# A change to a kernel

A Trainium2 kernel in Tile. Each change is traced through the code before it is run; then its result is given, and at the end why.

## The inputs

From the reference program:

~~~python
D_MODEL = 2048
BATCH = 1
SEQ = 256
DEPTH = 2
GRID_W = 64
HEAD_DIM = 128
MIX_WIDTH = D_MODEL
EPS = 1e-6
A_WIDTH = MIX_WIDTH // 2
A_GROUPS = 8
A_GROUP_DIM = A_WIDTH // A_GROUPS
CHUNK = 128
B_WIDTH = MIX_WIDTH - A_WIDTH
HYENA_ORDER = 2
HYENA_EMB = 33
HYENA_BANDS = (HYENA_EMB - 1) // 2
HYENA_FFN = 64
HYENA_TARGET = 1e-2
HYENA_FAST = 0.3
HYENA_SLOW = 1.5
AB_IN = 2 * A_WIDTH + (HYENA_ORDER + 1) * B_WIDTH
C_WIDTH = MIX_WIDTH // 2
C_HEADS = C_WIDTH // HEAD_DIM
NA_KH = 8
NA_KW = 16
D_WIDTH = MIX_WIDTH - C_WIDTH
D_HEADS = 8
D_HALF = D_WIDTH // (2 * D_HEADS)
Q_BLOCK = 128
ROPE_THETA = 10000.0
CD_IN = 3 * C_WIDTH + 3 * D_WIDTH
D_FF = 256 * ((8 * D_MODEL // 3 + 255) // 256)
N_EVEN = (DEPTH + 1) // 2
N_ODD = DEPTH // 2
kernel_name = 'hybrid_gmlp_hyena_natten_diffattn_encoder'
_first_inputs = setup_inputs
~~~

The reference program's inputs, by name, type and shape:

~~~text
x: float32 [1, 256, 2048]
norm_mix: float32 [2, 2048]
norm_ffn: float32 [2, 2048]
w_out: float32 [2, 2048, 2048]
ffn_up: float32 [2, 2048, 11264]
ffn_conv_w: float32 [2, 3, 11264]
ffn_conv_b: float32 [2, 11264]
ffn_down: float32 [2, 5632, 2048]
final_norm: float32 [2048]
ab_w_in: float32 [1, 2048, 5120]
a_vnorm: float32 [1, 1024]
a_ws: float32 [1, 8, 128, 128]
a_bs: float32 [1, 8, 128]
b_conv_w: float32 [1, 3, 3072]
b_conv_b: float32 [1, 3072]
b_filt_w1: float32 [1, 33, 64]
b_filt_b1: float32 [1, 64]
b_filt_w2: float32 [1, 64, 64]
b_filt_b2: float32 [1, 64]
b_filt_w3: float32 [1, 64, 4096]
b_filt_freq: float32 [1, 2, 64]
b_skip: float32 [1, 2, 1024]
cd_w_in: float32 [1, 2048, 6144]
c_rpb: float32 [1, 8, 15, 31]
d_lambda: float32 [1, 4, 64]
d_subln: float32 [1, 128]
~~~

## The kernel

This version passes the check below.

~~~python
import math
from collections import deque
from contextlib import ExitStack
import numpy as np
import concourse.bass as bass
import concourse.tile as tile
from concourse import mybir
from concourse.masks import make_identity
from concourse._compat import with_exitstack
F32 = mybir.dt.float32
BF16 = mybir.dt.bfloat16
F32R = mybir.dt.float32r
AF = mybir.ActivationFunctionType
ALU = mybir.AluOpType
AX = mybir.AxisListType
PSUM = bass.MemoryType.PSUM
P = 128
T = 256
NT = 2
D = 2048
NB = 512
KT = D // P
FF = 5632
EPS = 1e-6
AW = 1024
HALF = 512
MAGIC = 12582912.0
TWO_PI = 2.0 * math.pi
C1 = 6.28125
C2 = float(np.float32(TWO_PI - C1) - np.float32(0))
C2 = float((np.float32(C2).view(np.int32) & np.int32(-4096)).view(np.float32))
C3 = TWO_PI - C1 - C2
PI_LIM = 3.1415925
LAM_INIT = 0.8 - 0.6 * math.exp(-0.3 * 1)
FFN_HALVES = [(0, 6), (6, 11)]
OUT_PARTS = [(0, 12), (12, 4)]
N_RAW = 4
N_SPLIT = 4
CK = 2
LEAD_DMA = 6
LEAD_SPLIT = 2
LC_WAIT = 3
def bc(ap, pos, n):
    u = ap.unsqueeze(pos)
    shape = list(u.shape)
    shape[pos] = n
    return u.to_broadcast(shape)
@with_exitstack
def trunk(ctx: ExitStack, tc: tile.TileContext, A, out, dbg=None):
    nc = tc.nc
    ACT, DVE, PE, POOL = nc.scalar, nc.vector, nc.tensor, nc.gpsimd
    cp = ctx.enter_context(tc.tile_pool(name="cp", bufs=1))
    wp = ctx.enter_context(tc.tile_pool(name="wp", bufs=1))
    ep = ctx.enter_context(tc.tile_pool(name="ep", bufs=1))
    ps = ctx.enter_context(tc.tile_pool(name="ps", bufs=1, space=PSUM))
    uid = [0]
    def nm(s):
        uid[0] += 1
        return f"{s}{uid[0]}"
    def acc_tile():
        return ps.tile([P, NB], F32, tag="acc", name=nm("acc"), bufs=4)
    def tp_tile():
        return ps.tile([P, NB], F32, tag="tp", name=nm("tp"), bufs=4)
    def dump(key, ap):
        if dbg is not None and key in dbg:
            nc.gpsimd.dma_start(dbg[key], ap)
    chunks = []
    def plan(w, k0, nk, c0):
        for k in range(k0, k0 + nk, CK):
            chunks.append((w, k, c0))
    def plan_block(w, c0):
        plan(w, 0, KT, c0)
    w_in = [A["ab_w_in"], A["cd_w_in"]]
    IN0 = [AW, AW + NB, 0, NB]
    for h in range(2):
        IN0 += [2048 + s * 1024 + h * HALF for s in range(3)]
    IN1 = []
    for base in (0, 3072):
        for g in range(2):
            IN1 += [base + s * 1024 + g * NB for s in (2, 0, 1)]
    for layer, cols in enumerate((IN0, IN1)):
        for c0 in cols:
            plan_block(w_in[layer], c0)
        for k0, nk in OUT_PARTS:
            for n in range(4):
                plan(A["w_out"][layer], k0, nk, n * NB)
        for b0, b1 in FFN_HALVES:
            for b in range(b0, b1):
                plan_block(A["ffn_up"][layer], b * NB)
                plan_block(A["ffn_up"][layer], FF + b * NB)
            for n in range(4):
                plan(A["ffn_down"][layer], 4 * b0, 4 * (b1 - b0), n * NB)
    raws, splits = {}, {}
    st = {"dma": 0, "split": 0, "use": 0}
    def issue_dma(i):
        w, k, c0 = chunks[i]
        r = wp.tile([P, CK, NB], F32, tag="raw", name=nm("raw"), bufs=N_RAW)
        nc.sync.dma_start(
            r, w[k * P:(k + CK) * P, c0:c0 + NB].rearrange("(k p) c -> p k c", p=P))
        raws[i] = r
    def issue_split(i):
        r = raws.pop(i)
        wh = wp.tile([P, CK, NB], F32R, tag="wh", name=nm("wh"), bufs=N_SPLIT)
        wl = wp.tile([P, CK, NB], F32R, tag="wl", name=nm("wl"), bufs=N_SPLIT)
        ACT.copy(wh, r)
        DVE.tensor_tensor(wl, r, wh.bitcast(F32), ALU.subtract)
        splits[i] = (wh, wl)
    def feed(i):
        with tc.high_priority():
            while st["dma"] < min(len(chunks), i + LEAD_DMA):
                issue_dma(st["dma"])
                st["dma"] += 1
            while st["split"] < min(len(chunks), i + LEAD_SPLIT):
                issue_split(st["split"])
                st["split"] += 1
    soon, later = deque(), deque()
    BLOCKED = object()
    def step(q):
        for task in list(q):
            try:
                if next(task) is not BLOCKED:
                    return
            except StopIteration:
                q.remove(task)
                return
    def between():
        if soon:
            for _ in range(len(soon)):
                step(soon)
        elif later:
            step(later)
    def settle(upto=None):
        while soon:
            step(soon)
        while later and (upto is None or upto in later):
            step(later)
    def gemm(xs, w, k0, c0):
        accs = [acc_tile() for _ in range(NT)]
        n = len(xs)
        for j in range(0, n, CK):
            i = st["use"]
            st["use"] += 1
            feed(i)
            assert chunks[i][1:] == (k0 + j, c0), (chunks[i], k0, j, c0)
            wh, wl = splits.pop(i)
            for q in range(CK):
                xh, xl = xs[j + q]()
                for t in range(NT):
                    ts_ = slice(t * P, (t + 1) * P)
                    first, last = j + q == 0, j + q == n - 1
                    PE.matmul(accs[t], lhsT=xh[:, ts_], rhs=wh[:, q], start=first, stop=False)
                    PE.matmul(accs[t], lhsT=xh[:, ts_], rhs=wl[:, q], start=False, stop=False)
                    mm = PE.matmul(accs[t], lhsT=xl[:, ts_], rhs=wh[:, q], start=False, stop=last)
            with tc.issue_after(mm.ins):
                if j + CK < n:
                    between()
                elif later:
                    step(later)
        return accs
    class Parts:
        def __init__(self, h, l):
            self.h, self.l, self.done = h, l, set()
        def tile(self, k):
            def get():
                assert k in self.done, k
                return self.h[:, k], self.l[:, k]
            return get
        def tiles(self, n):
            return [self.tile(k) for k in range(n)]
        def wrote(self, k, n=1):
            self.done.update(range(k, k + n))
    def mm3(o, ah, al, bh, bl, start, stop):
        PE.matmul(o, lhsT=ah, rhs=bh, start=start, stop=False)
        PE.matmul(o, lhsT=ah, rhs=bl, start=False, stop=False)
        PE.matmul(o, lhsT=al, rhs=bh, start=False, stop=stop)
    def split_to(hi, lo, src):
        ACT.copy(hi, src)
        DVE.tensor_tensor(lo, src, hi.bitcast(F32), ALU.subtract)
    x_sb = cp.tile([P, NT, D], F32, tag="x", name="x_sb")
    def load_x(n):
        nc.sync.dma_start(
            x_sb[:, :, n * NB:(n + 1) * NB],
            A["x"][:, n * NB:(n + 1) * NB].rearrange("(t p) c -> p t c", p=P))
    gains = cp.tile([P, 4, KT], F32, tag="gains", name="gains")
    with tc.high_priority():
        nc.sync.dma_start(gains, A["gains"])
        for n in range(4):
            load_x(n)
            if n < 2:
                for _ in range(2):
                    issue_dma(st["dma"])
                    st["dma"] += 1
    ident = cp.tile([P, P], F32, tag="ident", name="ident")
    make_identity(nc, ident)
    nhalf = cp.tile([P, 16], F32, tag="nhalf", name="nhalf")
    POOL.memset(nhalf, -0.5)
    ones = cp.tile([P, 1], F32, tag="ones", name="ones")
    POOL.memset(ones, 1.0)
    hth = cp.tile([P, KT, T], F32R, tag="hth", name="hth")
    htl = cp.tile([P, KT, T], F32R, tag="htl", name="htl")
    def rsqrt_to(dst, ssq, n, width):
        m = ep.tile([P, width], F32, tag="rsq", name=nm("rsq"), bufs=2)
        DVE.tensor_scalar(m, ssq, 1.0 / n, EPS, op0=ALU.mult, op1=ALU.add)
        POOL.tensor_tensor(dst, m, nhalf[:, :width], ALU.pow)
    def e_tile():
        return ep.tile([P, NB], F32, tag="e", name=nm("e"), bufs=3)
    def junk_tile():
        return ep.tile([P, NB], BF16, tag="junk", name=nm("junk"), bufs=1)
    class Norm:
        def __init__(self, gi):
            self.gi = gi
            self.ss = ep.tile([P, NT, 4], F32, tag="ss", name=nm("ss"), bufs=2)
            self.h = Parts(hth, htl)
        def squares(self, n):
            for t in range(NT):
                ACT.activation(junk_tile(), x_sb[:, t, n * NB:(n + 1) * NB], AF.Square,
                               accum_out=self.ss[:, t, n:n + 1])
        def turn(self, n):
            for j in range(2):
                tp = tp_tile().rearrange("p (k t) -> p k t", k=2)
                for q in range(2):
                    kt = 4 * n + 2 * j + q
                    for t in range(NT):
                        PE.transpose(tp[:, q, t * P:(t + 1) * P],
                                     x_sb[:, t, kt * P:(kt + 1) * P], ident)
                for q in range(2):
                    kt = 4 * n + 2 * j + q
                    g = gains[:, self.gi, kt:kt + 1]
                    self.last = ACT.activation(hth[:, kt], tp[:, q], AF.Copy, scale=g)
                    DVE.scalar_tensor_tensor(htl[:, kt], tp[:, q], g, hth[:, kt].bitcast(F32),
                                             op0=ALU.mult, op1=ALU.subtract)
                    self.h.wrote(kt)
        def turn_soon(self, n):
            def run():
                self.turn(n)
                yield
            soon.append(run())
        def finish(self):
            s = ep.tile([P, NT], F32, tag="ssum", name=nm("ssum"), bufs=2)
            DVE.tensor_reduce(s, self.ss, AX.X, ALU.add)
            self.rs = ep.tile([P, NT], F32, tag="rs", name=nm("rs"), bufs=2)
            rsqrt_to(self.rs, s, D, NT)
    def add_residual(accs, n):
        for t in range(NT):
            xs = x_sb[:, t, n * NB:(n + 1) * NB]
            DVE.tensor_tensor(xs, accs[t], xs, ALU.add)
    def evac(accs, rs):
        es = []
        for t in range(NT):
            e = e_tile()
            ACT.activation(e, accs[t], AF.Copy, scale=rs[:, t:t + 1])
            es.append(e)
        return es
    def transposed(es):
        tps = []
        for j in range(2):
            tp = tp_tile().rearrange("p (k t) -> p k t", k=2)
            for q in range(2):
                f = 2 * j + q
                for t in range(NT):
                    PE.transpose(tp[:, q, t * P:(t + 1) * P], es[t][:, f * P:(f + 1) * P], ident)
            tps.append(tp)
        return tps
    def dwconv(es, cw, base, dst):
        tps = transposed(es)
        for f in range(4):
            tp = tps[f // 2][:, f % 2]
            w = cw[:, base + f]
            d = dst[:, f]
            ACT.activation(d, tp, AF.Identity, bias=w[:, 3:4], scale=w[:, 1:2])
            DVE.scalar_tensor_tensor(d[:, 1:T], tp[:, 0:T - 1], w[:, 0:1], d[:, 1:T],
                                     op0=ALU.mult, op1=ALU.add)
            DVE.scalar_tensor_tensor(d[:, 0:T - 1], tp[:, 1:T], w[:, 2:3], d[:, 0:T - 1],
                                     op0=ALU.mult, op1=ALU.add)
    def out_proj(layer, mix, waits, norm):
        for part, (k0, nk) in enumerate(OUT_PARTS):
            settle(waits[part])
            xs = [mix[k // 4].tile(k % 4) for k in range(k0, k0 + nk)]
            for n in range(4):
                accs = gemm(xs, A["w_out"][layer], k0, n * NB)
                add_residual(accs, n)
                if part == 1:
                    norm.squares(n)
                    norm.turn_soon(n)
    def ffn(layer, pre, norm, each):
        with tc.tile_pool(name=f"ffn{layer}", bufs=1) as fp:
            g = Parts(fp.tile([P, 24, T], F32R, tag="gth", name=nm("gth")),
                      fp.tile([P, 24, T], F32R, tag="gtl", name=nm("gtl")))
            cw = fp.tile([P, 2 * FF // P, 4], F32, tag="cw", name=nm("cw"))
            nc.gpsimd.dma_start(cw, A["ffn_conv"][layer])
            pair = []
            def glu(es, s, c0, k):
                d = fp.tile([P, 4, T], F32, tag=f"cv{s}", name=nm("cv"), bufs=2)
                dwconv(es, cw, c0 // P, d)
                pair.append(d)
                if s == 0:
                    ACT.activation(d, d, AF.Silu)
                else:
                    gt, vt = pair
                    pair.clear()
                    DVE.tensor_tensor(gt, gt, vt, ALU.mult)
                    split_to(g.h[:, k:k + 4], g.l[:, k:k + 4], gt)
                    g.wrote(k, 4)
                yield
            for part, (b0, b1) in enumerate(FFN_HALVES):
                g.done.clear()
                for b in range(b0, b1):
                    for s in range(2):
                        c0 = s * FF + b * NB
                        accs = gemm(pre.h.tiles(KT), A["ffn_up"][layer], 0, c0)
                        if part == 0 and b == 0 and s == 0:
                            pre.finish()
                        soon.append(glu(evac(accs, pre.rs), s, c0, 4 * (b - b0)))
                for n in range(4):
                    accs = gemm(g.tiles(4 * (b1 - b0)), A["ffn_down"][layer], 4 * b0, n * NB)
                    add_residual(accs, n)
                    if part == 1:
                        norm.squares(n)
                        each(n)
            settle()
    def layer0(pre, norm):
        with ExitStack() as es_:
            mp = es_.enter_context(tc.tile_pool(name="mix0", bufs=1))
            def mt(shape, tag, dt=F32, bufs=1):
                return mp.tile(shape, dt, tag=tag, name=nm(tag), bufs=bufs)
            def mix_tile(i):
                return Parts(mt([P, 4, T], f"mh{i}", F32R), mt([P, 4, T], f"ml{i}", F32R))
            mix = [mix_tile(i) for i in range(3)]
            w_in = A["ab_w_in"]
            fsm = mt([P, 4], "fsm")
            nc.scalar.dma_start(fsm, A["filt_small"])
            w1 = mt([33, 64], "w1")
            nc.scalar.dma_start(w1, A["b_filt_w1"])
            w2 = mt([64, P], "w2")
            nc.scalar.dma_start(w2, A["filt_w2"])
            zt = mt([33, T], "ko")
            nc.scalar.dma_start(zt, A["filt_z"])
            fh = mt([P, 4, P], "fh", F32R)
            fl = mt([P, 4, P], "fl", F32R)
            gh = mt([P, 4, T], "gh", F32R)
            gl = mt([P, 4, T], "gl", F32R)
            for tl, key in ((fh, "dft_f_hi"), (fl, "dft_f_lo"), (gh, "dft_g_hi"), (gl, "dft_g_lo")):
                nc.gpsimd.dma_start(tl, A[key])
            hcw = mt([P, 24, 4], "hcw")
            nc.gpsimd.dma_start(hcw, A["hy_conv"])
            skip = mt([P, 2, 8], "skip")
            nc.gpsimd.dma_start(skip, A["hy_skip"])
            avg = mt([P, AW], "w")
            nc.gpsimd.dma_start(avg, A["a_vnorm"].partition_broadcast(P))
            wst = mt([P, 8, P], "tm")
            nc.gpsimd.dma_start(wst, A["a_wst"])
            bst = mt([P, 8], "bst")
            nc.gpsimd.dma_start(bst, A["a_bst"])
            CQ = 256
            hs = mt([P, T], "hs")
            hd = mt([P, T], "hd")
            def filt_mlp():
                h = zt
                for i, w in enumerate((w1, w2)):
                    r = P if i else 64
                    pt = tp_tile()[:r, :T]
                    PE.matmul(pt, lhsT=w, rhs=h, start=True, stop=True)
                    a = mt([r, T], "uv")
                    DVE.tensor_scalar(a, pt, fsm[:r, i:i + 1], fsm[:r, 2 + i:3 + i],
                                      op0=ALU.add, op1=ALU.mult)
                    m = mt([r, T], "zh")
                    DVE.tensor_scalar(m, a, 1.0 / TWO_PI, MAGIC, op0=ALU.mult, op1=ALU.add)
                    DVE.tensor_scalar(m, m, MAGIC, None, op0=ALU.subtract)
                    for c in (C1, C2, C3):
                        DVE.scalar_tensor_tensor(a, m, -c, a, op0=ALU.mult, op1=ALU.add)
                    DVE.tensor_scalar(a, a, PI_LIM, -PI_LIM, op0=ALU.min, op1=ALU.max)
                    h = hs if i else mt([64, T], "zl")
                    ACT.activation(h, a, AF.Sin)
                    yield
                    yield
                DVE.memset(hs[64:, 0:1], 0.0)
                DVE.tensor_scalar(hd[:64], hs[:64], -1.0, None, op0=ALU.mult)
                DVE.tensor_copy(hd[64:], hs[64:])
            def forward(ah, al, per):
                pe, po = (tp_tile().rearrange("p (j c) -> p j c", j=2) for _ in range(2))
                for p, o in ((1, po), (0, pe)):
                    for r in range(2):
                        i = (p, r) if per else (p,)
                        mm3(o[:, r], fh[:, 2 * p + r], fl[:, 2 * p + r],
                            ah[(slice(None),) + i], al[(slice(None),) + i], True, True)
                return pe, po
            def butterfly(pe, po, dst):
                t = mt([P, 2, CQ], "ko")
                ACT.copy(t, po)
                DVE.tensor_tensor(dst[:, 0], pe, t, ALU.add)
                DVE.tensor_tensor(dst[:, 1], pe, t, ALU.subtract)
            def filt_unit(half, order, kq, rn):
                for pc in range(2):
                    c0 = half * HALF + pc * CQ
                    win = mt([P, 2, CQ], "uh")
                    nc.scalar.dma_start(win, A["decay"][:, :, c0:c0 + CQ])
                    w3 = mt([P, CQ], "ul")
                    nc.scalar.dma_start(w3, A["filt_w3"][:, order, c0:c0 + CQ])
                    sd = mt([P, 2, 2, CQ], "uv")
                    sdh = mt([P, 2, 2, CQ], "zh", F32R)
                    sdl = mt([P, 2, 2, CQ], "zl", F32R)
                    ha = mt([P, CQ], "ha")
                    has = []
                    for p in range(2):
                        pt = tp_tile().rearrange("p (j c) -> p j c", j=2)
                        for j, h in enumerate((hs, hd)):
                            PE.matmul(pt[:, j], lhsT=h[:, p * P:(p + 1) * P], rhs=w3,
                                      start=True, stop=True)
                        DVE.tensor_tensor(sd[:, p], pt, bc(win[:, p], 1, 2), ALU.mult)
                        split_to(sdh[:, p], sdl[:, p], sd[:, p])
                        ab = mt([P, 2, CQ], "ko")
                        ACT.activation(ab, sd[:, p], AF.Abs)
                        has.append(ab[:, 0] if p else ha)
                        DVE.tensor_tensor(has[p], ab[:, 0], ab[:, 1], ALU.max)
                    yield
                    yield
                    pn = tp_tile()
                    for q in range(2):
                        for p in range(2):
                            PE.matmul(pn[:, q:q + 1], lhsT=has[p][:, q * P:(q + 1) * P], rhs=ones,
                                      start=p == 0, stop=p == 1)
                    nrm = mt([P, 2], "nrm")
                    DVE.tensor_scalar(nrm, pn[:, :2], 256.0, None, op0=ALU.mult)
                    DVE.reciprocal(rn[:, 2 * pc:2 * pc + 2], nrm)
                    pe, po = forward(sdh, sdl, True)
                    butterfly(pe, po, kq[pc])
                    yield
            def long_conv(half, order, u, kq, rn, dst):
                def back(pc, wh, wl):
                    py = tp_tile().rearrange("p (q s) -> p q s", q=2)
                    for q in range(2):
                        cs = slice(q * P, (q + 1) * P)
                        for i, r in ((0, 0), (1, 0), (0, 1), (1, 1)):
                            mm3(py[:, q], wh[:, i, r, cs], wl[:, i, r, cs],
                                gh[:, 2 * i + r], gl[:, 2 * i + r], i + r == 0, i + r == 2)
                        f = 2 * pc + q
                        ACT.activation(dst[:, f], u[:, f], AF.Copy,
                                       scale=skip[:, order, 4 * half + f:4 * half + f + 1])
                        dv = dst[:, f].rearrange("p (s two) -> p two s", two=2)
                        DVE.scalar_tensor_tensor(dv, py[:, q].rearrange("p (two s) -> p two s", two=2), rn[:, f:f + 1], dv,
                                                 op0=ALU.mult, op1=ALU.add)
                for pc in range(2):
                    uh = mt([P, 2, CQ], "uh", F32R)
                    ul = mt([P, 2, CQ], "ul", F32R)
                    tu = tp_tile().rearrange("p (j c) -> p j c", j=2)
                    for q in range(2):
                        uv_ = u[:, 2 * pc + q].rearrange("p (s two) -> p two s", two=2)
                        for p in range(2):
                            PE.transpose(tu[:, p, q * P:(q + 1) * P], uv_[:, p], ident)
                    split_to(uh, ul, tu)
                    yield
                    pe, po = forward(uh, ul, False)
                    uv = mt([P, 2, 2, CQ], "uv")
                    butterfly(pe, po, uv)
                    k = kq[pc]
                    w = mt([P, 2, 2, CQ], "w")
                    tm = mt([P, 2, 2, CQ], "tm")
                    DVE.tensor_tensor(tm, k, uv, ALU.mult)
                    DVE.tensor_tensor(w[:, :, 0], tm[:, :, 0], tm[:, :, 1], ALU.add)
                    DVE.tensor_tensor(tm[:, :, 0], k[:, :, 0], uv[:, :, 1], ALU.mult)
                    DVE.tensor_tensor(tm[:, :, 1], k[:, :, 1], uv[:, :, 0], ALU.mult)
                    DVE.tensor_tensor(w[:, :, 1], tm[:, :, 0], tm[:, :, 1], ALU.subtract)
                    wh = mt([P, 2, 2, CQ], "zh", F32R)
                    wl = mt([P, 2, 2, CQ], "zl", F32R)
                    split_to(wh, wl, w)
                    for _ in range(LC_WAIT):
                        yield
                    back(pc, wh, wl)
                    yield
            def spatial(n, gu, gv):
                for j in range(2):
                    sp = tp_tile().rearrange("p (g t c) -> p g t c", g=2, t=2)
                    for q in range(2):
                        g = 2 * j + q
                        PE.matmul(sp[:, q], lhsT=wst[:, 4 * n + g],
                                  rhs=gv[:, :, g * P:(g + 1) * P], start=True, stop=True)
                        us = gu[:, :, g * P:(g + 1) * P]
                        DVE.scalar_tensor_tensor(us, sp[:, q], bst[:, 4 * n + g:4 * n + g + 1], us,
                                                 op0=ALU.add, op1=ALU.mult)
                yield
                yield
                for j, tp in enumerate(transposed([gu[:, t] for t in range(NT)])):
                    split_to(mix[n].h[:, 2 * j:2 * j + 2], mix[n].l[:, 2 * j:2 * j + 2], tp)
                mix[n].wrote(0, 4)
                yield
            later.append(filt_mlp())
            kqs, rns = {}, {}
            def filt(half, order, tags):
                kq = [mt([P, 2, 2, CQ], tg) for tg in tags]
                rn = mt([P, 4], f"rn{half}{order}")
                kqs[half, order], rns[half, order] = kq, rn
                yield from filt_unit(half, order, kq, rn)
            later.append(filt(0, 0, ("ka0", "ka1")))
            later.append(filt(0, 1, ("kb0", "kb1")))
            later.append(filt(1, 0, ("mh3", "ml3")))
            gvs = []
            ssv = mt([P, NT, 2], "ssv")
            for n in range(2):
                accs = gemm(pre.h.tiles(KT), w_in, 0, AW + n * NB)
                if n == 0:
                    pre.finish()
                gv = mt([P, NT, NB], ("cx0", "cx1")[n])
                for t in range(NT):
                    ACT.activation(gv[:, t], accs[t], AF.Gelu, scale=pre.rs[:, t:t + 1])
                    ACT.activation(junk_tile(), gv[:, t], AF.Square, accum_out=ssv[:, t, n:n + 1])
                gvs.append(gv)
            sv = mt([P, NT], "sv")
            DVE.tensor_reduce(sv, ssv, AX.X, ALU.add)
            rsv = mt([P, NT], "rsv")
            rsqrt_to(rsv, sv, AW, NT)
            for n in range(2):
                for t in range(NT):
                    DVE.scalar_tensor_tensor(gvs[n][:, t], gvs[n][:, t], rsv[:, t:t + 1],
                                             avg[:, n * NB:(n + 1) * NB],
                                             op0=ALU.mult, op1=ALU.mult)
            for n in range(2):
                accs = gemm(pre.h.tiles(KT), w_in, 0, n * NB)
                gu = mt([P, NT, NB], "cx2")
                for t in range(NT):
                    ACT.activation(gu[:, t], accs[t], AF.Gelu, scale=pre.rs[:, t:t + 1])
                later.appendleft(spatial(n, gu, gvs[n]))
            mix.append(None)
            def conv_task(es, s, half, cx):
                d = mt([P, 4, T], f"cx{s}")
                dwconv(es, hcw, s * 8 + half * 4, d)
                cx[("u", 0) if s == 0 else s] = d
                yield
            def filt_late(half, order, tags):
                while (0, 0) not in convolved:
                    yield BLOCKED
                yield from filt(half, order, tags)
            def order_task(half, order, cx):
                while ("u", order) not in cx:
                    yield BLOCKED
                u = cx["u", order]
                yield from long_conv(half, order, u, kqs[half, order], rns[half, order], u)
                convolved.add((half, order))
                while order + 1 not in cx:
                    yield BLOCKED
                d = cx[order + 1]
                DVE.tensor_tensor(d, d, u, ALU.mult)
                if order == 0:
                    cx["u", 1] = d
                else:
                    if half == 1:
                        mix[3] = mix_tile(3)
                    m = mix[2 + half]
                    split_to(m.h, m.l, d)
                    m.wrote(0, 4)
                yield
            cxs = [{}, {}]
            convolved = set()
            mark = order_task(0, 1, cxs[0])
            later.append(order_task(0, 0, cxs[0]))
            later.append(filt_late(1, 1, ("ka0", "ka1")))
            later.append(mark)
            later.append(order_task(1, 0, cxs[1]))
            later.append(order_task(1, 1, cxs[1]))
            for half in range(2):
                for s in range(3):
                    accs = gemm(pre.h.tiles(KT), w_in, 0, 2048 + s * 1024 + half * HALF)
                    soon.append(conv_task(evac(accs, pre.rs), s, half, cxs[half]))
            out_proj(0, mix, (mark, None), norm)
    def layer1(pre, norm):
        with ExitStack() as es_:
            mp = es_.enter_context(tc.tile_pool(name="mix1", bufs=1))
            def mt(shape, tag, dt=F32, bufs=1):
                return mp.tile(shape, dt, tag=tag, name=nm(tag), bufs=bufs)
            mix = [Parts(mt([P, 4, T], f"mh{i}", F32R), mt([P, 4, T], f"ml{i}", F32R))
                   for i in range(4)]
            w_in = A["cd_w_in"]
            rope = mt([P, NT, 2, 64], "rope")
            nc.gpsimd.dma_start(rope, A["rope"])
            sub = mt([P, 1], "sub")
            nc.gpsimd.dma_start(sub, A["d_subln"].rearrange("(p o) -> p o", o=1))
            subs = mt([P, 1], "subs")
            DVE.tensor_scalar(subs, sub, 1.0 - LAM_INIT, None, op0=ALU.mult)
            lp = mt([P, 2, 2, 64], "lp")
            nc.gpsimd.dma_start(lp, A["d_lambda"].partition_broadcast(P))
            lpr = mt([P, 2, 64], "lpr")
            DVE.tensor_tensor(lpr, lp[:, :, 0], lp[:, :, 1], ALU.mult)
            le = mt([P, 2], "le")
            DVE.tensor_reduce(le, lpr, AX.X, ALU.add)
            ACT.activation(le, le, AF.Exp)
            lam = mt([P, 1], "lam")
            DVE.tensor_tensor(lam, le[:, 0:1], le[:, 1:2], ALU.subtract)
            DVE.tensor_scalar(lam, lam, LAM_INIT, None, op0=ALU.add)
            def pv_split(src):
                tp = tp_tile().rearrange("p (k t) -> p k t", k=2)
                for kt in range(2):
                    for t in range(NT):
                        PE.transpose(tp[:, kt, t * P:(t + 1) * P],
                                     src[:, t, kt * P:(kt + 1) * P], ident)
                ph = mt([P, 2, T], "ph", F32R)
                pl = mt([P, 2, T], "pl", F32R)
                split_to(ph, pl, tp)
                return ph, pl
            def split_v(accs):
                vh = mt([P, NT, NB], "vh", F32R, 2)
                vl = mt([P, NT, NB], "vl", F32R, 2)
                for t in range(NT):
                    ACT.activation(vh[:, t], accs[t], AF.Copy, scale=pre.rs[:, t:t + 1])
                    DVE.scalar_tensor_tensor(vl[:, t], accs[t], pre.rs[:, t:t + 1],
                                             vh[:, t].bitcast(F32), op0=ALU.mult, op1=ALU.subtract)
                return vh, vl
            def turn_qk(es, name, dst, rotary):
                th = mt([P, 4, T], name + "h", F32R)
                tl = mt([P, 4, T], name + "l", F32R)
                if rotary:
                    rot = []
                    for t, e in enumerate(es):
                        ev = e.rearrange("p (m two d) -> p m two d", two=2, d=32)
                        a = mt([P, 8, 2, 32], "ra", F32, 2)
                        b = mt([P, 8, 2, 32], "rb")
                        cos = rope[:, t, 0].rearrange("p (two d) -> p two d", two=2)
                        sin = rope[:, t, 1].rearrange("p (two d) -> p two d", two=2)
                        DVE.tensor_tensor(a, ev, bc(cos, 1, 8), ALU.mult)
                        for i in range(2):
                            DVE.tensor_tensor(b[:, :, i], ev[:, :, 1 - i], bc(sin[:, i], 1, 8), ALU.mult)
                        DVE.tensor_tensor(a, a, b, ALU.add)
                        rot.append(a.rearrange("p m two d -> p (m two d)"))
                    es = rot
                dst[name] = None
                if rotary:
                    yield
                    yield
                for j, tp in enumerate(transposed(es)):
                    split_to(th[:, 2 * j:2 * j + 2], tl[:, 2 * j:2 * j + 2], tp)
                dst[name] = th, tl
                yield
            def load_bias(head):
                bias = mt([P, NT, 4, 64], "bias", F32, 2)
                for r in range(4):
                    nc.gpsimd.dma_start(bias[(r % 2) * 64:(r % 2) * 64 + 64, r // 2],
                                        A["rpb_band"][head, :, 3 - r:7 - r])
                return bias.rearrange("p t r c -> p t (r c)")
            sc_c = float(np.float32(128.0 ** -0.5))
            sc_d = float(np.float32(64.0 ** -0.5))
            def na_heads(g, dst):
                while dst.get("k") is None:
                    yield BLOCKED
                (qh, ql), (kh, kl), (vh, vl) = dst["q"], dst["k"], dst["v"]
                for hh in range(4):
                    bias = load_bias(4 * g + hh)
                    sc = tp_tile().rearrange("p (t k) -> p t k", t=2)
                    for t in range(NT):
                        ts_ = slice(t * P, (t + 1) * P)
                        mm3(sc[:, t], qh[:, hh, ts_], ql[:, hh, ts_], kh[:, hh], kl[:, hh], True, True)
                    s_sb = mt([P, NT, T], "s0", F32, 2)
                    DVE.scalar_tensor_tensor(s_sb, sc, sc_c, bias, op0=ALU.mult, op1=ALU.add)
                    nmx = mt([P, NT], "nmx", F32, 2)
                    DVE.tensor_reduce(nmx, s_sb, AX.X, ALU.max, negate=True)
                    sm = mt([P, NT], "sm", F32, 2)
                    for t in range(NT):
                        ACT.activation(s_sb[:, t], s_sb[:, t], AF.Exp, bias=nmx[:, t:t + 1],
                                       accum_out=sm[:, t:t + 1])
                    rc = mt([P, NT], "rc", F32, 2)
                    DVE.reciprocal(rc, sm)
                    for t in range(NT):
                        DVE.tensor_scalar(s_sb[:, t], s_sb[:, t], rc[:, t:t + 1], None, op0=ALU.mult)
                    yield
                    yield
                    ph, pl = pv_split(s_sb)
                    yield
                    ov = tp_tile()[:, :T]
                    for kt in range(2):
                        hs_ = slice(hh * P, (hh + 1) * P)
                        mm3(ov, vh[:, kt, hs_], vl[:, kt, hs_], ph[:, kt], pl[:, kt], kt == 0, kt == 1)
                    split_to(mix[g].h[:, hh], mix[g].l[:, hh], ov)
                    mix[g].wrote(hh)
                    yield
            def da_heads(g, dst):
                while dst.get("k") is None:
                    yield BLOCKED
                (qh, ql), (kh, kl), (vh, vl) = dst["q"], dst["k"], dst["v"]
                ob = mt([P, NT, 4, P], "ob")
                for hh in range(4):
                    es, rcs = [], []
                    for m in range(2):
                        rws = slice(64 * m, 64 * m + 64)
                        sc = tp_tile().rearrange("p (t k) -> p t k", t=2)
                        for t in range(NT):
                            ts_ = slice(t * P, (t + 1) * P)
                            mm3(sc[:, t], qh[rws, hh, ts_], ql[rws, hh, ts_],
                                kh[rws, hh], kl[rws, hh], True, True)
                        nmx = mt([P, NT], "nmx", F32, 2)
                        DVE.tensor_reduce(nmx, sc, AX.X, ALU.max, negate=True)
                        nms = mt([P, NT], "nms", F32, 2)
                        DVE.tensor_scalar(nms, nmx, sc_d, None, op0=ALU.mult)
                        sm = mt([P, NT], "sm", F32, 2)
                        e = mt([P, NT, T], f"s{m}", F32, 2)
                        for t in range(NT):
                            ACT.activation(e[:, t], sc[:, t], AF.Exp, bias=nms[:, t:t + 1], scale=sc_d,
                                           accum_out=sm[:, t:t + 1])
                        rc = mt([P, NT], f"rc{m}", F32, 2)
                        DVE.reciprocal(rc, sm)
                        es.append(e)
                        rcs.append(rc)
                    DVE.tensor_scalar(rcs[1], rcs[1], lam, None, op0=ALU.mult)
                    for t in range(NT):
                        DVE.tensor_scalar(es[1][:, t], es[1][:, t], rcs[1][:, t:t + 1], None, op0=ALU.mult)
                        DVE.scalar_tensor_tensor(es[0][:, t], es[0][:, t], rcs[0][:, t:t + 1], es[1][:, t],
                                                 op0=ALU.mult, op1=ALU.subtract)
                    yield
                    yield
                    ph, pl = pv_split(es[0])
                    yield
                    ov = tp_tile().rearrange("p (t q d) -> p t q d", t=2, q=2)[:, :, 0]
                    for t in range(NT):
                        ts_ = slice(t * P, (t + 1) * P)
                        for kt in range(2):
                            hs_ = slice(hh * P, (hh + 1) * P)
                            mm3(ov[:, t], ph[:, kt, ts_], pl[:, kt, ts_], vh[:, kt, hs_], vl[:, kt, hs_],
                                kt == 0, kt == 1)
                    ACT.copy(ob[:, :, hh], ov)
                    yield
                so = mt([P, NT, 4], "so")
                for t in range(NT):
                    for hh in range(4):
                        ACT.activation(junk_tile()[:, :P], ob[:, t, hh], AF.Square,
                                       accum_out=so[:, t, hh:hh + 1])
                ro = mt([P, NT, 4], "ro")
                rsqrt_to(ro.rearrange("p t h -> p (t h)"), so.rearrange("p t h -> p (t h)"), P, 8)
                for t in range(NT):
                    for hh in range(4):
                        DVE.tensor_scalar(ob[:, t, hh], ob[:, t, hh], ro[:, t, hh:hh + 1], None, op0=ALU.mult)
                yield
                yield
                m = mix[2 + g]
                for j, tp in enumerate(transposed([ob[:, t].rearrange("p h d -> p (h d)") for t in range(NT)])):
                    k = 2 * j
                    ACT.activation(m.h[:, k:k + 2], tp, AF.Copy, scale=subs)
                    DVE.scalar_tensor_tensor(m.l[:, k:k + 2], tp, subs, m.h[:, k:k + 2].bitcast(F32),
                                             op0=ALU.mult, op1=ALU.subtract)
                m.wrote(0, 4)
                yield
            marks = []
            for base, heads in ((0, na_heads), (3072, da_heads)):
                for g in range(2):
                    dst = {}
                    for s, name in ((2, "v"), (0, "q"), (1, "k")):
                        accs = gemm(pre.h.tiles(KT), w_in, 0, base + s * 1024 + g * NB)
                        if base == 0 and g == 0 and name == "v":
                            pre.finish()
                        if name == "v":
                            dst["v"] = split_v(accs)
                        else:
                            soon.append(turn_qk(evac(accs, pre.rs), name, dst, base > 0))
                    h = heads(g, dst)
                    later.append(h)
                    marks.append(h)
            out_proj(1, mix, (marks[2], None), norm)
    n0, n1, n2, n3, n4 = Norm(0), Norm(1), Norm(2), Norm(3), Norm(None)
    n0.turn(0)
    def start():
        for n in range(1, 4):
            n0.turn(n)
            yield
        with tc.issue_after(n0.last.ins):
            for n in range(4):
                n0.squares(n)
    soon.append(start())
    layer0(n0, n1)
    dump("x1", x_sb)
    ffn(0, n1, n2, n2.turn_soon)
    dump("x2", x_sb)
    layer1(n2, n3)
    dump("x3", x_sb)
    fin = ctx.enter_context(tc.tile_pool(name="fin", bufs=1))
    fg = fin.tile([P, D], F32, tag="fg", name="fg")
    nc.gpsimd.dma_start(fg, A["final_norm"].partition_broadcast(P))
    def gained(n):
        if n < 3:
            for t in range(NT):
                xs = x_sb[:, t, n * NB:(n + 1) * NB]
                DVE.tensor_tensor(xs, xs, fg[:, n * NB:(n + 1) * NB], ALU.mult)
    ffn(1, n3, n4, gained)
    n4.finish()
    rs = n4.rs
    for n in (3, 0, 1, 2):
        for t in range(NT):
            xs = x_sb[:, t, n * NB:(n + 1) * NB]
            if n == 3:
                DVE.scalar_tensor_tensor(xs, xs, rs[:, t:t + 1], fg[:, n * NB:(n + 1) * NB],
                                         op0=ALU.mult, op1=ALU.mult)
            elif t == 0:
                ACT.activation(xs, xs, AF.Copy, scale=rs[:, t:t + 1])
            else:
                DVE.tensor_scalar(xs, xs, rs[:, t:t + 1], None, op0=ALU.mult)
            q = nc.sync if t else nc.scalar
            q.dma_start(out[t * P:(t + 1) * P, n * NB:(n + 1) * NB], xs)
def _round12(a):
    b = a.astype(np.float32).view(np.uint32).astype(np.uint64)
    b = b + 0x7FF + ((b >> 12) & 1)
    return (b & 0xFFFFF000).astype(np.uint32).view(np.float32)
def _constants():
    f4 = np.float32
    c = {}
    f = np.arange(128) + 0.5
    s = np.arange(128)
    ff = np.empty((P, 4, P))
    gg = np.empty((P, 4, 2, P))
    for p in range(2):
        ang = np.pi * np.outer(2 * s + p, f) / 256.0
        for r, fn in enumerate((np.cos, np.sin)):
            ff[:, 2 * p + r] = fn(ang)
            gg[:, r, p] = fn(ang).T
            gg[:, 2 + r, p] = (1 - 2 * p) * fn(ang).T
    for key, m in (("dft_f", ff), ("dft_g", gg.reshape(P, 4, T))):
        hi = _round12(m.astype(f4))
        c[key + "_hi"] = hi
        c[key + "_lo"] = _round12((m - hi).astype(f4))
    order = np.concatenate([np.arange(0, T, 2), np.arange(1, T, 2)])
    t = (np.arange(T, dtype=f4) / f4(T - 1)).astype(f4)
    w = (f4(2.0 * math.pi) * np.arange(T, dtype=f4) / f4(T)).astype(f4)
    st = np.arange(15, dtype=f4) / f4(15)
    bands = np.append(f4(1e-4) * (f4(1) - st) + f4(15) * st, f4(15)).astype(f4)
    wb = (w[:, None] * bands[None]).astype(f4)
    z = np.concatenate([t[:, None], np.cos(wb), -np.sin(wb)], axis=1).astype(f4)
    c["filt_z"] = np.ascontiguousarray(z[order].T)
    mx, mn = math.log(1e-2) / 0.3, math.log(1e-2) / 1.5
    st = np.arange(1023, dtype=f4) / f4(1023)
    deltas = np.abs(np.append(f4(mn) * (f4(1) - st) + f4(mx) * st, f4(mx)).astype(f4))
    dec = np.exp(-t[:, None] * deltas).astype(f4)
    c["decay"] = np.ascontiguousarray(dec[order].reshape(2, P, 1024).transpose(1, 0, 2))
    inv = (f4(1) / (f4(10000.0) ** (np.arange(32, dtype=f4) * f4(2.0) / f4(64)))).astype(f4)
    ang = (np.arange(T, dtype=f4)[:, None] * inv[None]).astype(f4)
    co, si = np.cos(ang).astype(f4), np.sin(ang).astype(f4)
    rope = np.stack([np.concatenate([co, co], 1), np.concatenate([-si, si], 1)], 1)
    c["rope"] = np.ascontiguousarray(rope.reshape(2, P, 2, 64).transpose(1, 0, 2, 3))
    return c
def _arrays(inp):
    i = {k: np.asarray(v) for k, v in inp.items()}
    a = _constants()
    def col(v):
        return v.reshape(-1, P).T
    a["x"] = i["x"][0]
    a["gains"] = np.stack([col(i["norm_mix"][0]), col(i["norm_ffn"][0]),
                           col(i["norm_mix"][1]), col(i["norm_ffn"][1])], 1)
    a["w_out"] = i["w_out"]
    a["ffn_up"] = i["ffn_up"]
    a["ffn_down"] = i["ffn_down"]
    a["ab_w_in"] = i["ab_w_in"][0]
    a["cd_w_in"] = i["cd_w_in"][0]
    a["final_norm"] = i["final_norm"]
    def conv(w, b):
        return np.concatenate([w, b[None]], 0).reshape(4, -1, P).transpose(2, 1, 0)
    a["ffn_conv"] = np.stack([conv(i["ffn_conv_w"][l], i["ffn_conv_b"][l]) for l in range(2)])
    a["hy_conv"] = conv(i["b_conv_w"][0], i["b_conv_b"][0])
    a["hy_skip"] = i["b_skip"][0].reshape(2, 8, P).transpose(2, 0, 1)
    small = np.stack([i["b_filt_b1"][0], i["b_filt_b2"][0],
                      i["b_filt_freq"][0, 0], i["b_filt_freq"][0, 1]], 1)
    a["filt_small"] = np.concatenate([small, small], 0)
    a["b_filt_w1"] = i["b_filt_w1"][0]
    w2 = i["b_filt_w2"][0]
    a["filt_w2"] = np.concatenate([w2, w2], 1)
    a["filt_w3"] = i["b_filt_w3"][0].reshape(64, 2, 2, 1024).transpose(2, 0, 1, 3).reshape(P, 2, 1024)
    a["a_vnorm"] = i["a_vnorm"][0]
    a["a_wst"] = i["a_ws"][0].transpose(2, 0, 1)
    a["a_bst"] = i["a_bs"][0].T
    a["rpb_band"] = np.full((8, 64, 7, 64), -1e30, np.float32)
    for c in range(64):
        c0 = min(max(c - 8, 0), 64 - 16)
        a["rpb_band"][:, c, :, c0:c0 + 16] = i["c_rpb"][0][:, 4:11, c0 - c + 15:c0 - c + 31]
    a["d_lambda"] = i["d_lambda"][0].reshape(2, 2, 64)
    a["d_subln"] = i["d_subln"][0]
    return {k: np.ascontiguousarray(v) for k, v in a.items()}
def kernel(**inputs):
    import concourse.bacc as bacc
    from concourse.bass_utils import run_bass_kernel_spmd
    nc = bacc.Bacc("TRN2", target_bir_lowering=False, num_devices=1)
    host = _arrays(inputs)
    arrays, aps = {}, {}
    for k, v in host.items():
        arrays[f"in_{k}"] = v
        aps[k] = nc.dram_tensor(f"in_{k}", v.shape, mybir.dt.from_np(v.dtype), kind="ExternalInput").ap()
    o = nc.dram_tensor("out_0", (T, D), F32, kind="ExternalOutput").ap()
    with tile.TileContext(nc) as tc:
        trunk(tc, aps, o)
    r = run_bass_kernel_spmd(nc, [arrays], core_ids=[0])
    return r.results[0]["out_0"].reshape(1, T, D)
~~~

## The check

Each version is built for the chip and then run in the instruction-level simulator with its race detector on. The run must end, and the outputs must be finite and agree with the reference within bounds. A version can fail by a data race, a semaphore race, a deadlock, NaN or inf, wrong values, a read of memory that it has not written, or a refusal by the build. The simulator fills memory that was never written with NaN and refuses most reads of bytes that still belong to an earlier tile. Tile gives a tile its slot at its first write; tiles of one tag take their slots in the order in which the code first writes them, while other ready work may be reordered; a deadlock over slots is found when the kernel is built.

## Change 1, to the kernel above

~~~diff
--- before.py
+++ after.py
@@ -183,9 +183,10 @@
             A["x"][:, n * NB:(n + 1) * NB].rearrange("(t p) c -> p t c", p=P))
     gains = cp.tile([P, 4, KT], F32, tag="gains", name="gains")
     with tc.high_priority():
-        nc.sync.dma_start(gains, A["gains"])
         for n in range(4):
             load_x(n)
+            if n == 0:
+                nc.sync.dma_start(gains, A["gains"])
             if n < 2:
                 for _ in range(2):
                     issue_dma(st["dma"])
@@ -201,7 +202,7 @@
     def rsqrt_to(dst, ssq, n, width):
         m = ep.tile([P, width], F32, tag="rsq", name=nm("rsq"), bufs=2)
         DVE.tensor_scalar(m, ssq, 1.0 / n, EPS, op0=ALU.mult, op1=ALU.add)
-        POOL.tensor_tensor(dst, m, nhalf[:, :width], ALU.pow)
+        return POOL.tensor_tensor(dst, m, nhalf[:, :width], ALU.pow)
     def e_tile():
         return ep.tile([P, NB], F32, tag="e", name=nm("e"), bufs=3)
     def junk_tile():
@@ -239,7 +240,7 @@
             s = ep.tile([P, NT], F32, tag="ssum", name=nm("ssum"), bufs=2)
             DVE.tensor_reduce(s, self.ss, AX.X, ALU.add)
             self.rs = ep.tile([P, NT], F32, tag="rs", name=nm("rs"), bufs=2)
-            rsqrt_to(self.rs, s, D, NT)
+            return rsqrt_to(self.rs, s, D, NT)
     def add_residual(accs, n):
         for t in range(NT):
             xs = x_sb[:, t, n * NB:(n + 1) * NB]
@@ -328,29 +329,25 @@
             mix = [mix_tile(i) for i in range(3)]
             w_in = A["ab_w_in"]
             fsm = mt([P, 4], "fsm")
-            nc.scalar.dma_start(fsm, A["filt_small"])
             w1 = mt([33, 64], "w1")
-            nc.scalar.dma_start(w1, A["b_filt_w1"])
             w2 = mt([64, P], "w2")
-            nc.scalar.dma_start(w2, A["filt_w2"])
             zt = mt([33, T], "ko")
-            nc.scalar.dma_start(zt, A["filt_z"])
             fh = mt([P, 4, P], "fh", F32R)
             fl = mt([P, 4, P], "fl", F32R)
             gh = mt([P, 4, T], "gh", F32R)
             gl = mt([P, 4, T], "gl", F32R)
-            for tl, key in ((fh, "dft_f_hi"), (fl, "dft_f_lo"), (gh, "dft_g_hi"), (gl, "dft_g_lo")):
-                nc.gpsimd.dma_start(tl, A[key])
             hcw = mt([P, 24, 4], "hcw")
-            nc.gpsimd.dma_start(hcw, A["hy_conv"])
             skip = mt([P, 2, 8], "skip")
-            nc.gpsimd.dma_start(skip, A["hy_skip"])
             avg = mt([P, AW], "w")
-            nc.gpsimd.dma_start(avg, A["a_vnorm"].partition_broadcast(P))
             wst = mt([P, 8, P], "tm")
-            nc.gpsimd.dma_start(wst, A["a_wst"])
             bst = mt([P, 8], "bst")
-            nc.gpsimd.dma_start(bst, A["a_bst"])
+            def load_constants():
+                for tl, key in ((fsm, "filt_small"), (w1, "b_filt_w1"), (w2, "filt_w2"), (zt, "filt_z"),
+                                (fh, "dft_f_hi"), (fl, "dft_f_lo"), (wst, "a_wst"), (bst, "a_bst")):
+                    nc.gpsimd.dma_start(tl, A[key])
+                nc.gpsimd.dma_start(avg, A["a_vnorm"].partition_broadcast(P))
+                for tl, key in ((hcw, "hy_conv"), (skip, "hy_skip"), (gh, "dft_g_hi"), (gl, "dft_g_lo")):
+                    nc.gpsimd.dma_start(tl, A[key])
             CQ = 256
             hs = mt([P, T], "hs")
             hd = mt([P, T], "hd")
@@ -393,9 +390,9 @@
                 for pc in range(2):
                     c0 = half * HALF + pc * CQ
                     win = mt([P, 2, CQ], "uh")
-                    nc.scalar.dma_start(win, A["decay"][:, :, c0:c0 + CQ])
+                    nc.gpsimd.dma_start(win, A["decay"][:, :, c0:c0 + CQ])
                     w3 = mt([P, CQ], "ul")
-                    nc.scalar.dma_start(w3, A["filt_w3"][:, order, c0:c0 + CQ])
+                    nc.gpsimd.dma_start(w3, A["filt_w3"][:, order, c0:c0 + CQ])
                     sd = mt([P, 2, 2, CQ], "uv")
                     sdh = mt([P, 2, 2, CQ], "zh", F32R)
                     sdl = mt([P, 2, 2, CQ], "zl", F32R)
@@ -483,22 +480,23 @@
                     split_to(mix[n].h[:, 2 * j:2 * j + 2], mix[n].l[:, 2 * j:2 * j + 2], tp)
                 mix[n].wrote(0, 4)
                 yield
-            later.append(filt_mlp())
             kqs, rns = {}, {}
             def filt(half, order, tags):
                 kq = [mt([P, 2, 2, CQ], tg) for tg in tags]
                 rn = mt([P, 4], f"rn{half}{order}")
                 kqs[half, order], rns[half, order] = kq, rn
                 yield from filt_unit(half, order, kq, rn)
-            later.append(filt(0, 0, ("ka0", "ka1")))
-            later.append(filt(0, 1, ("kb0", "kb1")))
-            later.append(filt(1, 0, ("mh3", "ml3")))
             gvs = []
             ssv = mt([P, NT, 2], "ssv")
             for n in range(2):
                 accs = gemm(pre.h.tiles(KT), w_in, 0, AW + n * NB)
                 if n == 0:
-                    pre.finish()
+                    with tc.issue_after(pre.finish().ins):
+                        load_constants()
+                    later.append(filt_mlp())
+                    later.append(filt(0, 0, ("ka0", "ka1")))
+                    later.append(filt(0, 1, ("kb0", "kb1")))
+                    later.append(filt(1, 0, ("mh3", "ml3")))
                 gv = mt([P, NT, NB], ("cx0", "cx1")[n])
                 for t in range(NT):
                     ACT.activation(gv[:, t], accs[t], AF.Gelu, scale=pre.rs[:, t:t + 1])
~~~

### Trace

1. Hunks in order.
 - The `gains` load moves behind `load_x(0)` on the sync queue (tag `gains`).
 - `rsqrt_to` and `finish` now return the Pool `tensor_tensor` instruction.
 - In `layer0`, the constant loads move into `load_constants`, all on gpsimd. They touch `fsm, w1, w2, zt("ko"), fh, fl, wst("tm"), bst, avg("w"), hcw, skip, gh, gl`.
 - `win` ("uh") and `w3` ("ul") loads move from scalar to gpsimd.
 - The four `later.append` calls (`filt_mlp` and three `filt`) and `load_constants` move behind the first `gemm`, under `issue_after(pre.finish().ins)`.

2. `gains`. First reader: `n0.turn(0)`, through `g = gains[:, self.gi, kt:kt + 1]`. That call is traced after the whole load block, so the write still comes first in the trace and Tile gives it a semaphore. Closed.

3. Return values. `pre.finish().ins` is the Pool `pow` instruction, the same kind of object as `mm.ins`. The block's DMAs are issued on Pool, so they receive NoSync edges to an earlier Pool instruction. `finish` reads `ss`. Its squares are traced in `start()`'s fourth step, at the fourth of seven `between()` calls in the first gemm. No loop arises between the loads and `pow`. Closed.

4. Does any reader of a constant get traced before its load? `filt_mlp` (`w1, w2, fsm, zt`) is appended after `load_constants()`. `avg` is read after the second gemm, `wst` and `bst` in `spatial`, `fh` and `fl` in `filt_unit`, `hcw` in `conv_task`, `skip` and `gh` in `long_conv`. All come later. Tag "ko": `zt` is still its first writer, before `ab`. Tags "w" and "tm": `avg` and `wst` come before `long_conv`. F32 sources into F32R tiles were already gpsimd DMAs, and `win` and `w3` are plain F32 copies, which are legal on gpsimd. Closed.

5. The moved appends change how many `later` steps are taken before each gemm ends. Is that harmless? Step costs, counting the `StopIteration` call:
 - `filt_mlp`: 4 yields, so 5.
 - `filt`: 3 yields for each of 2 `pc`, so 7.
 - `spatial`: 4.
 - `conv_task`: 2, on `soon`.
 - `order_task`: `long_conv` has 5 yields per `pc` (transpose at 1, forward at 2, `back` at 5), so 10; step 11 does `DVE.tensor_tensor(d, d, u, ALU.mult)`; step 12 stops.
 A 16-tile gemm has 7 `between()` calls plus one unconditional final `step(later)`: 8 later steps, or 6 when a `conv_task` uses two.

6. Before the change. Gemms A0, A1 (gv), B0, B1 (gu), C0..C5 (half 0 s=0,1,2, half 1 s=0,1,2).
 - A0: 4 for `start`, 4 for mlp.
 - A1: mlp 1, filt00 7.
 - B0: filt01 7, filt10 1.
 - B1: spatial 4, filt10 4.
 - C0: spatial 4, filt10 2, two blocked.
 - C1: order00 6. C2: order00 6, done.
 - C3: filt_late 6.
 - C4: filt_late 1, mark 5.
 - C5: mark 6, reaching 11.
 So every read of half 0's `cx1` and `cx2` by `mark` is traced before half 1's s=2 `conv_task`, which runs in `settle`.

7. After the change.
 - A0: `later` is empty, so 0.
 - A1: mlp 5, filt00 3.
 - B0: filt00 4, filt01 4.
 - B1: spatial 4, filt01 3, filt10 1.
 - C0: spatial 4, filt10 4 (5 of 7).
 - C1: filt10 2, order00 4.
 - C2: order00 6 (10).
 - C3: order00 2, done; filt_late 4.
 - C4: filt_late 3, mark 3.
 - C5: mark 6, reaching 9.
 Four steps were lost and the two idle ones absorbed, so `mark` is two behind. Its step 10 (`back` for pc=1) and step 11 (the multiply and `split_to`) remain.

8. What is traced in between? At C5's first `between()`, half 1's s=1 `conv_task` runs. `transposed(es)` fills two `tp` tiles, then ACT writes `d = mt([P, 4, T], "cx1")`, a tag with `bufs=1`. The old `cx1` tile is `cx["u", 1]`, mark's `u`, still read and written by step 10 (`ACT.activation(dst[:, f], u[:, f], ...)` with dst = u) and read by step 11. So the new d waits for step 11, and its two `tp` tiles stay held. The old code had this overlap too, with mark at 5: steps 6 to 10 could use the other two `tp` slots (`tu`, then `pe`/`po`, then `py`), and step 11 came before any further pair. That is the line that let it through.

9. In the new order, after C5 the s=2 `conv_task` goes on `soon`, and `out_proj` calls `settle(waits[0])`, whose first loop is `while soon: step(soon)`. That traces s=2's two `tp` tiles and its write into tag `cx2`. The old `cx2` is mark's `d`, read at step 11. Only then does `while later and ... upto in later` step mark to 10, where `py = tp_tile()` is written.

10. Slots of `tp` (`bufs=4`), first written in code order: s=1's pair (two slots), mark steps 6 and 7 through the other two (freed by `split_to` and `butterfly`), s=2's pair (those two), then `py`. To get a slot, `py` needs one of the four back. s=1's pair is freed after the dwconv into new `cx1`, which needs old `cx1` released, which needs steps 10 and 11, hence `py`. s=2's pair needs old `cx2` released, which needs step 11, whose `u` is made by step 10, hence `py`. The cycle closes. Priorities cannot move `py` ahead of s=2's pair.

11. Could s=2's pair be kept from filling? Its `es` are evacuated from C5's accumulators. Three `e` slots with s=1's pair already consumed by its transposes allow it. If they were blocked, `py` would still sit behind them. No escape.

12. Remaining: half 1's s=0 writes `cx0` in C4, after order00 finished in C3. Closed. `kqs` entries exist before their reads, since `filt` tasks never block. Closed.

13. Forecast: the loads and the queue moves hold. The delayed task queue leaves `mark` two steps short and forms a slot cycle over `tp`, `cx1` and `cx2` that no schedule avoids. It would be found while the kernel is built, ahead of any numeric effect.

Verdict before the run: it deadlocks (chance of passing: 6 in 100).

### Result

The version deadlocked.

~~~text
DeadlockException: Deadlock detected!
Tile cx1508_2392 (needed by I-2403, InstActivation from kernel.py::271) is waiting for a slot of tag 'cx1' of pool 'mix0' (bufs=1); all of that tag's slots are held by cx1358_1629.
Tile cx2546_2613 (needed by I-2624, InstActivation from kernel.py::271) is waiting for a slot of tag 'cx2' of pool 'mix0' (bufs=1); all of that tag's slots are held by cx2402_1899.
Tile tp549_2636 (needed by I-2637, InstMatmult from kernel.py::173) is waiting for a slot of tag 'tp' of pool 'ps' (bufs=4); all of that tag's slots are held by tp509_2393, tp510_2398, tp547_2614, tp548_2619.
Tile wh612_3011 (needed by I-3013, InstTensorCopy from kernel.py::105) is waiting for a slot of tag 'wh' of pool 'wp' (bufs=4); all of that tag's slots are held by wh573_2765, wh576_2783, wh605_2945, wh609_2992.
Tile raw611_3009 (needed by I-3010, InstDMACopy from kernel.py::98) is waiting for a slot of tag 'raw' of pool 'wp' (bufs=4); all of that tag's slots are held by raw598_2907, raw601_2925, raw604_2943, raw608_2990.
If the tiles on a line above must be live at the same time, raise bufs= for their tag or give some of them another tag.
  line 876, in kernel: with tile.TileContext(nc) as tc:
~~~

## Trying a fix

Steps 7 to 10 found this cycle: new `cx1508_2392` waits for `cx1358_1629`, new `cx2546_2613` for `cx2402_1899`, and `py`, `tp549_2636`, for two conv pairs. `wh` and `raw` queue behind. A repair must return two `later` steps before C3; the gu loop precedes the idle calls.

~~~diff
--- before.py
+++ after.py
@@ -517,4 +517,5 @@
                 for t in range(NT):
                     ACT.activation(gu[:, t], accs[t], AF.Gelu, scale=pre.rs[:, t:t + 1])
+                step(later)
                 later.appendleft(spatial(n, gu, gvs[n]))
             mix.append(None)
~~~

B0 leaves filt01 at 5, B1 leaves filt10 at 3, and C0 finishes filt10 at 7. Then order00 takes 6 steps in C1 and 6 in C2, so C3 to C5 repeat the passing order and mark reaches 11 before s=2's pair. The added calls trace one empty resume and one `forward` with at most three `tp` tiles. The remaining risk is a fault of the moved loads that the deadlock hid. Chance of passing: 90 in 100.

The patched version passed the check.

The run confirms that one `step(later)` in each pass of the gu loop cures the deadlock with the moved loads kept; it was not run on a chip. "Must return two" overstates: by count one step suffices, since step 10 then precedes s=2's pair and step 11 takes no `tp` slot. "Before C3" is no limit, and "the idle calls" are gone: C0's eight are used. The cure rests on step counts, as the passing order of the first kernel already did; `settle`'s order is another place, untested.

## Why change 1 failed

The check's text gives the first half of the rule: tiles of one tag are first written in code order. The other half is Tile's release: a slot is free only after the last use of its tile. `py` therefore cannot pass a pair of `tp` tiles traced before it. Before the change, `mark` ended the input gemms at step 11, so no step that needs a `tp` slot was left when `settle` ran `soon` first.

On a chip. The build stops while the instructions are being ordered, so no program exists and nothing reaches a chip.

The trace in hindsight. The forecast was right. Steps 7 to 10 decided it: `mark` at 9, s=2's pair traced ahead of `py`, then the cycle over `tp`, `cx1` and `cx2`.

Step 1 puts the four `later.append` calls under `issue_after`; in the diff only `load_constants()` stands in that block, and the count of steps is the same either way. Step 12's reason that filt tasks never block overlooks `filt_late`, which yields `BLOCKED` until (0, 0) is convolved; it stands ahead of the half 1 order tasks in `later`, so its entry of `kqs` still exists before it is read. Step 10 leaves out the one `tp` tile of `mark`'s step 5, which is also traced after s=1's pair; it is released before s=2's pair and changes nothing. The held slots settle step 11's doubt whether s=2's pair could stay out of them. The patched version keeps the hunks of steps 2 to 4 and passed, so none of them fails the check.

To carry over. When a change moves where generator tasks are queued, recount the steps each task has taken at every later point where another task first writes a tile of a tag whose slots are all held by tiles that the first task still uses. Then check that the first task's remaining steps can run with the slots that the waiting tasks leave free.
